# Hybrid layer: forgetting and ALiBi attention, mLSTM, gated merge, output projection

A Trainium2 kernel in Tile, and a series of changes to it. Each change is traced through the code, then its result is given.

The kernel normalises 512 tokens of width 1024, transposes them into `h_hi` and `h_lo`, and computes each large projection as three float32r matmuls on high and low parts. Weights are streamed in units of 256 columns (`w_out` in quarters of 512 columns) through `queue`, while `weave` places the attention or mLSTM steps of one branch between the projection matmuls of the next. `gate_rows` computes the forget and input gates once and leaves their rows in DRAM scratch and `a_col`. Each branch's output is gated and added into `merged`, which the output projection multiplies by `w_out` before the residual and the final norm. Tile inserts the waits and slot releases; the PE keeps its written order throughout, and ACT, DVE and Pool keep theirs in the main part of the prologue.

## The inputs

The reference program's inputs, by name, type and shape:

~~~text
x: float32 [1, 512, 1024]
norm_g: float32 [1, 1024]
w_in: float32 [1, 1024, 9232]
fox_b_f: float32 [1, 8]
mlstm_conv_w: float32 [1, 4, 512]
mlstm_b_i: float32 [1, 4]
mlstm_b_f: float32 [1, 4]
mlstm_head_g: float32 [1, 512]
w_branch: float32 [1, 3, 512, 1024]
w_out: float32 [1, 1024, 1024]
final_norm_g: float32 [1024]
~~~

## The kernel

This version passes the check below.

~~~python
from contextlib import ExitStack
import concourse.bass as bass
import concourse.tile as tile
from concourse import mybir
from concourse.masks import make_identity
from concourse._compat import with_exitstack
F32 = mybir.dt.float32
F32R = mybir.dt.float32r
AF = mybir.ActivationFunctionType
ALU = mybir.AluOpType
PSUM = bass.MemoryType.PSUM
DRAM = bass.MemoryType.DRAM
P = 128
S = 512
D = 1024
NB = S // P
KD = D // P
HD = 64
BW = 512
KB = BW // P
UC = 256
EPS = 1e-6
NEG = -1e30
BIG = 3e38
W_RAW = 2
W_SPLIT = 3
AHEAD = 3
FETCH = 5
UNIT = 6 * KD * S
A_Q, A_K, A_V, A_Z, A_F = 0, 512, 1024, 1536, 2048
B_Q, B_K, B_V, B_Z = 2056, 2568, 3080, 3592
C_QK, C_V, C_O, C_Z, C_I, C_F = 4104, 4616, 5128, 5640, 6152, 6156
GATES = 6160
R_CF, R_CI, R_AF = 0, 32, 64
LO = 8
NR = R_AF + 8
@with_exitstack
def hybrid_kernel(ctx: ExitStack, tc: tile.TileContext, x, norm_g, w_in, fox_b_f, mlstm_conv_w,
                  mlstm_b_i, mlstm_b_f, mlstm_head_g, w_branch, w_out, final_norm_g, out):
    nc = tc.nc
    x, out = x[0], out[0]
    w_in_v = w_in[0].rearrange("(k p) c -> p k c", p=P)
    w_out_v = w_out[0].rearrange("(k p) c -> p k c", p=P)
    w_br_v = [w_branch[0, n].rearrange("(k p) c -> p k c", p=P) for n in range(3)]
    const = ctx.enter_context(tc.tile_pool(name="const", bufs=1))
    hn_pool = ctx.enter_context(tc.tile_pool(name="hn", bufs=1))
    wpool = ctx.enter_context(tc.tile_pool(name="w", bufs=1))
    ypool = ctx.enter_context(tc.tile_pool(name="y", bufs=1))
    ev = ctx.enter_context(tc.tile_pool(name="ev", bufs=4))
    small = ctx.enter_context(tc.tile_pool(name="small", bufs=8))
    dram = ctx.enter_context(tc.tile_pool(name="scratch", bufs=1, space=DRAM))
    ps_pj = ctx.enter_context(tc.tile_pool(name="ps_pj", bufs=3, space=PSUM))
    ps_s = ctx.enter_context(tc.tile_pool(name="ps_s", bufs=2, space=PSUM))
    ps_t = ctx.enter_context(tc.tile_pool(name="ps_t", bufs=2, space=PSUM))
    ps_o = ctx.enter_context(tc.tile_pool(name="ps_o", bufs=1, space=PSUM))
    def split(hi, lo, src, scale=1.0):
        nc.scalar.activation(hi, src, AF.Copy, scale=scale)
        if scale == 1.0:
            nc.vector.tensor_tensor(lo, src, hi.bitcast(F32), ALU.subtract)
        else:
            nc.vector.scalar_tensor_tensor(lo, src, scale, hi.bitcast(F32), op0=ALU.mult, op1=ALU.subtract)
    class Unit:
        def __init__(self, view, c0, nk=KD, pool=None):
            self.view, self.c0, self.nk, self.pool = view, c0, nk, pool
            self.halves = [None] * (nk // 4)
            self.raws = [None] * (nk // 4)
        def fetch(self, h):
            raw = wpool.tile([P, 4, UC], F32, name="w_raw", bufs=W_RAW)
            nc.sync.dma_start(raw, self.view[:, 4 * h:4 * h + 4, self.c0:self.c0 + UC])
            self.raws[h] = raw
        def load(self, h, eng=None):
            if self.halves[h] is not None:
                return
            if self.raws[h] is None:
                self.fetch(h)
            pool, bufs = (self.pool or split_pool)[0]
            raw = self.raws[h]
            hi = pool.tile([P, 4, UC], F32R, name="w_hi", bufs=bufs)
            lo = pool.tile([P, 4, UC], F32R, name="w_lo", bufs=bufs)
            nc.scalar.activation(hi, raw, AF.Copy)
            (eng or nc.vector).tensor_tensor(lo, raw, hi.bitcast(F32), ALU.subtract)
            self.halves[h] = hi, lo
    class Quarter(Unit):
        def __init__(self, c, q, pool=None):
            super().__init__(w_out_v, c * BW, 4, pool)
            self.q = q
        def fetch(self, h):
            raw = wpool.tile([P, 4, UC], F32, name="w_raw", bufs=W_RAW)
            nc.sync.dma_start(raw.rearrange("p (k a) c -> p k (a c)", k=2),
                              self.view[:, 2 * self.q:2 * self.q + 2, self.c0:self.c0 + BW])
            self.raws[h] = raw
        def wide(self):
            return [t.rearrange("p (k a) c -> p k (a c)", k=2) for t in self.halves[0]]
    split_pool = [(wpool, W_SPLIT)]
    fin_pool = []
    queue = []
    look = [1, 1]
    def ahead(u, h):
        i = queue.index((u, h))
        for w, hw in queue[i:i + look[0]]:
            w.load(hw)
        for w, hw in queue[i + look[0]:i + look[1]]:
            if w.raws[hw] is None:
                w.fetch(hw)
    def proj_cols(u, act_hi, act_lo, evac):
        banks = [ps_pj.tile([P, S], F32, name="pj") for _ in range(2)]
        for h in range(u.nk // 4):
            ahead(u, h)
            hi, lo = u.halves[h]
            for b in range(2):
                cs = slice(b * P, b * P + P)
                bank = banks[b]
                for kk in range(4):
                    k = 4 * h + kk
                    nc.tensor.matmul(bank, hi[:, kk, cs], act_hi(k), start=k == 0, stop=False)
                    nc.tensor.matmul(bank, hi[:, kk, cs], act_lo(k), start=False, stop=False)
                    nc.tensor.matmul(bank, lo[:, kk, cs], act_hi(k), start=False, stop=k == u.nk - 1)
                    if k == u.nk - 1:
                        evac(b, bank)
                    yield 3 * S
    def proj_rows(u, act_hi, act_lo, evac, per=2):
        for tp in range(NB // per):
            bank = ps_pj.tile([P, per, UC], F32, name="pj")
            for t in range(per):
                tb = per * tp + t
                reg = bank[:, t]
                ts_ = slice(tb * P, tb * P + P)
                for h in range(2):
                    ahead(u, h)
                    hi, lo = u.halves[h]
                    for kk in range(4):
                        k = 4 * h + kk
                        nc.tensor.matmul(reg, act_hi(k)[:, ts_], hi[:, kk], start=k == 0, stop=False)
                        nc.tensor.matmul(reg, act_hi(k)[:, ts_], lo[:, kk], start=False, stop=False)
                        nc.tensor.matmul(reg, act_lo(k)[:, ts_], hi[:, kk], start=False, stop=k == KD - 1)
                        if k == KD - 1 and t == per - 1:
                            evac(tp, bank)
                        yield 3 * UC
    def run(*mains):
        for m in mains:
            for _ in m:
                pass
    def weave(mains, total, side, part=1.0):
        done, at = 0, 0
        for m in mains:
            for cost in m:
                at += cost
                while done < len(side) and at * len(side) >= part * total * (done + 1):
                    side[done]()
                    done += 1
        for f in side[done:]:
            f()
    ident = const.tile([P, P], F32, name="ident")
    make_identity(nc, ident)
    mask_q = const.tile([P, P], F32, name="mask_q")
    nc.gpsimd.memset(mask_q, 0.0)
    nc.gpsimd.affine_select(out=mask_q, in_=mask_q, pattern=[[-1, P]], compare_op=ALU.is_ge,
                            fill=NEG, base=0, channel_multiplier=1)
    mask_s = const.tile([P, P], F32, name="mask_s")
    nc.gpsimd.memset(mask_s, 0.0)
    nc.gpsimd.affine_select(out=mask_s, in_=mask_s, pattern=[[1, P]], compare_op=ALU.is_ge,
                            fill=NEG, base=0, channel_multiplier=-1)
    alibi = const.tile([P, S], F32, name="alibi")
    nc.gpsimd.iota(alibi, pattern=[[1, S]], base=P - S, channel_multiplier=-1,
                   allow_small_or_imprecise_dtypes=True)
    nc.gpsimd.affine_select(out=alibi, in_=alibi, pattern=[[-1, S]], compare_op=ALU.is_ge,
                            fill=NEG, base=S - P, channel_multiplier=1)
    eps_t = const.tile([P, 1], F32, name="eps_t")
    nc.gpsimd.memset(eps_t, EPS)
    mhalf = const.tile([P, 1], F32, name="mhalf")
    nc.gpsimd.memset(mhalf, -0.5)
    ones_r = const.tile([P, P], F32R, name="ones_r")
    nc.vector.tensor_scalar(ones_r, ident, 0.0, 1.0, op0=ALU.mult, op1=ALU.add)
    h_hi = hn_pool.tile([P, KD, S], F32R, name="h_hi")
    h_lo = hn_pool.tile([P, KD, S], F32R, name="h_lo")
    hh = lambda k: h_hi[:, k]
    hl = lambda k: h_lo[:, k]
    a_col = const.tile([P, NB, 4], F32, name="a_col")
    NGV = KB + 4 * KB
    gv = const.tile([P, NGV], F32, name="gv")
    gv4 = const.tile([P, KB], F32, name="gv4")
    scr = dram.tile([16, S], F32, name="scr")
    scr_r = dram.tile([4, S], F32, name="scr_r")
    merged = hn_pool.tile([P, KD, S], F32, name="merged")
    phase = ExitStack()
    att = phase.enter_context(tc.tile_pool(name="att", bufs=1))
    def new_bias():
        return att.tile([P, S], F32, name="bias", bufs=4)
    b_f = const.tile([NR, 1], F32, name="b_f")
    nc.vector.memset(b_f, 0.0)
    w_f = const.tile([P, KD, 16], F32, name="w_f")
    ctx.enter_context(tc.manual_schedule(engines={mybir.EngineType.PE}))
    def gate_rows():
        w_fs = att.tile([P, KD, P], F32R, name="pth", bufs=2)
        nc.vector.tensor_scalar(w_fs, h_hi[:, :, S - P:S].bitcast(F32), 0.0, None, op0=ALU.mult)
        for c, r, n in ((0, R_CF, 4), (4, R_CI, 4), (8, R_AF, 8)):
            split(w_fs[:, :, r:r + n], w_fs[:, :, r + LO:r + LO + n], w_f[:, :, c:c + n])
        fps = ps_pj.tile([P, S], F32, name="pj")
        for k in range(KD):
            nc.tensor.matmul(fps, w_fs[:, k], hh(k), start=k == 0, stop=False)
            nc.tensor.matmul(fps, w_fs[:, k], hl(k), start=False, stop=k == KD - 1)
        pre, shifted, lg, ones_s = (new_bias() for _ in range(4))
        cum = ev.tile([P, S], F32, name="ev")
        nc.scalar.activation(pre, fps, AF.Copy)
        nc.sync.dma_start(shifted[0:NR], pre[LO:LO + NR])
        nc.vector.scalar_tensor_tensor(pre[0:NR], pre[0:NR], b_f, shifted[0:NR], op0=ALU.add, op1=ALU.add)
        nc.scalar.activation(lg[0:NR], pre[0:NR], AF.Abs)
        nc.scalar.activation(lg[0:NR], lg[0:NR], AF.Exp, scale=-1.0)
        nc.scalar.activation(lg[0:NR], lg[0:NR], AF.Ln, bias=1.0)
        nc.vector.scalar_tensor_tensor(lg[0:NR], pre[0:NR], 0.0, lg[0:NR], op0=ALU.min, op1=ALU.subtract)
        nc.gpsimd.memset(ones_s, 1.0)
        nc.vector.tensor_tensor_scan(cum[0:NR], ones_s[0:NR], lg[0:NR], 0.0, op0=ALU.mult, op1=ALU.add)
        af = slice(R_AF, R_AF + 8)
        nc.scalar.activation(lg[af], cum[af], AF.Copy, scale=-1.0)
        nc.sync.dma_start(scr[0:8], lg[af])
        a_row, nm, em = shifted[0:4], ones_s[0:4], lg[0:4]
        nc.scalar.activation(a_row, pre[R_CI:R_CI + 4], AF.Copy)
        nc.vector.tensor_tensor(a_row, a_row, cum[0:4], ALU.subtract)
        nc.vector.tensor_tensor_scan(nm, a_row, a_row, 0.0, op0=ALU.max, op1=ALU.max)
        nc.vector.tensor_scalar(nm, nm, -1.0, None, op0=ALU.mult)
        nc.sync.dma_start(scr[8:12], nm)
        nc.vector.tensor_tensor(em, nm, cum[0:4], ALU.subtract)
        nc.scalar.activation(em, em, AF.Exp)
        nc.sync.dma_start(scr[12:16], em)
        def columns():
            aps = ps_o.tile([P, S], F32, name="po")
            for b in range(NB):
                nc.tensor.transpose(aps[:, 4 * b:4 * b + 4], a_row[:, b * P:(b + 1) * P], ident[0:4, 0:4])
            nc.vector.tensor_copy(a_col, aps[:, 0:4 * NB].rearrange("p (b h) -> p b h", h=4))
        return columns
    def rows(e):
        return slice(HD * e, HD * e + HD), slice(HD - HD * e, P - HD * e)
    def make_q(src, scale, name):
        res = []
        for e in range(2):
            r, o = rows(e)
            t = stk.tile([P, S], F32R, name=name)
            nc.scalar.activation(t[r], src[r], AF.Copy, scale=scale)
            nc.vector.scalar_tensor_tensor(t[o], src[r], scale, t[r].bitcast(F32),
                                           op0=ALU.mult, op1=ALU.subtract)
            res.append(t)
        return res
    def make_k(src, scale, name):
        res = []
        for e in range(2):
            r, o = rows(e)
            th = stk.tile([P, S], F32R, name=name + "h")
            tl = stk.tile([P, S], F32R, name=name + "l")
            nc.scalar.activation(th[r], src[r], AF.Copy, scale=scale)
            nc.vector.scalar_tensor_tensor(tl[r], src[r], scale, th[r].bitcast(F32),
                                           op0=ALU.mult, op1=ALU.subtract)
            nc.sync.dma_start(th[o].bitcast(F32), th[r].bitcast(F32))
            nc.sync.dma_start(tl[o].bitcast(F32), tl[r].bitcast(F32))
            res.append((th, tl))
        return res
    def silu2(bank, tag="zs"):
        z = att.tile([P, S], F32, name=tag, bufs=4)
        t = ev.tile([P, S], F32, name="ev")
        nc.scalar.activation(t, bank, AF.Tanh, scale=0.5)
        nc.vector.scalar_tensor_tensor(z, t, 1.0, bank, op0=ALU.add, op1=ALU.mult)
        return z
    def new_y():
        return (ypool.tile([P, S], F32R, name="y_hi", bufs=6),
                ypool.tile([P, S], F32R, name="y_lo", bufs=6))
    class Group:
        def __init__(self, g, cq, ck, cv, cz, bias, ys):
            self.g, self.bias, self.ys = g, bias, ys
            self.q, self.k, self.z = [], [], []
            self.u = {n: Unit(w_in_v, c + g * UC) for n, c in (("q", cq), ("k", ck), ("v", cv), ("z", cz))}
        def units(self, order):
            return [self.u[n] for n in order]
        def mains(self, order):
            return [getattr(self, "proj_" + n)() for n in order]
        def proj_q(self):
            def evac(b, bank):
                self.q += make_q(bank, HD ** -0.5, "sq_")
            yield from proj_cols(self.u["q"], hh, hl, evac)
        def proj_k(self):
            def evac(b, bank):
                self.k += make_k(bank, 1.0, "sk_")
            yield from proj_cols(self.u["k"], hh, hl, evac)
        def proj_z(self):
            yield from proj_cols(self.u["z"], hh, hl, lambda b, bank: self.z.append(silu2(bank)))
        def proj_v(self):
            self.v = att.tile([P, NB, 2, 2 * P], F32R, name="v", bufs=2)
            def evac(tp, bank):
                src = bank.rearrange("p t (r a b) -> p (t r) a b", r=2, b=HD)
                v = self.v[:, 2 * tp:2 * tp + 2].rearrange("p t r c -> p (t r) c")
                hi = v.rearrange("p r (a b) -> p r a b", b=HD)[:, :, 0:4:3, :]
                lo = v[:, :, HD:3 * HD].rearrange("p r (a b) -> p r a b", b=HD)
                nc.scalar.activation(hi, src, AF.Copy)
                nc.vector.tensor_tensor(lo, src, hi.bitcast(F32), ALU.subtract)
            yield from proj_rows(self.u["v"], hh, hl, evac)
        def scores(self, n):
            h, half = divmod(n, 2)
            if half == 0:
                self.bt = self.bias(4 * self.g + h)
            whole, diag = self.bt
            kh, kl = self.k[h]
            self.pr[n] = []
            for i in (2 * half, 2 * half + 1):
                w = (i + 1) * P
                sp = ps_s.tile([P, S], F32, name="sp")
                qs = self.q[h][:, i * P:(i + 1) * P]
                nc.tensor.matmul(sp[:, :w], qs, kh[:, :w], start=True, stop=False)
                nc.tensor.matmul(sp[:, :w], qs, kl[:, :w], start=False, stop=True)
                pr = (att.tile([P, S], F32, name="pr", bufs=2) if half else
                      att.tile([P, 2 * P], F32, name="pr0", bufs=2))
                nmax = small.tile([P, 1], F32, name="nmax")
                if diag is None:
                    nc.vector.tensor_tensor_reduce(pr[:, :w], sp[:, :w], whole[:, S - w:S], -1.0, BIG,
                                                   ALU.add, ALU.min, nmax)
                else:
                    dmax = small.tile([P, 1], F32, name="dmax") if i else nmax
                    ds_ = slice(w - P, w)
                    nc.vector.tensor_tensor_reduce(pr[:, ds_], sp[:, ds_], diag[:, ds_], -1.0, BIG,
                                                   ALU.add, ALU.min, dmax)
                    if i:
                        nc.vector.tensor_tensor_reduce(pr[:, :w - P], sp[:, :w - P], whole[:, :w - P], -1.0,
                                                       dmax, ALU.add, ALU.min, nmax)
                den = small.tile([P, 1], F32, name="den")
                nc.scalar.activation(pr[:, :w], pr[:, :w], AF.Exp, bias=nmax, scale=-1.0, accum_out=den)
                rden = small.tile([P, 1], F32, name="rden")
                nc.vector.reciprocal(rden, den)
                nc.scalar.activation(pr[:, :w], pr[:, :w], AF.Copy, scale=rden)
                self.pr[n].append(pr)
        def transposes(self, n):
            half = n % 2
            pth = att.tile([P, NB, 2 * P], F32R, name="pth", bufs=2)
            ptl = att.tile([P, NB, 2 * P], F32R, name="ptl", bufs=2)
            for ii, pr in enumerate(self.pr.pop(n)):
                i = 2 * half + ii
                tp = ps_t.tile([P, S], F32, name="pt")
                for j in range(i + 1):
                    nc.tensor.transpose(tp[:, j * P:(j + 1) * P], pr[:, j * P:(j + 1) * P], ident)
                cs = slice(ii * P, ii * P + P)
                split(pth[:, 0:i + 1, cs], ptl[:, 0:i + 1, cs],
                      tp[:, :(i + 1) * P].rearrange("p (j q) -> p j q", q=P))
            self.pt[n] = pth, ptl
        def values(self, n):
            h, half = divmod(n, 2)
            p, e = divmod(h, 2)
            pth, ptl = self.pt.pop(n)
            if half == 0:
                self.po = ps_o.tile([P, S], F32, name="po")
            po = self.po
            last = 2 * half + 1
            for j in range(last + 1):
                o0 = P if j == last else 0
                reg = po[:, half * 2 * P + o0:(half + 1) * 2 * P]
                vj = self.v[:, j, p, e * P:e * P + P]
                nc.tensor.matmul(reg, vj, pth[:, j, o0:], start=j == 0, stop=False)
                nc.tensor.matmul(reg, vj, ptl[:, j, o0:], start=False, stop=j == last)
            if half == 1:
                r, o = rows(e)
                if e == 0:
                    self.comb = ev.tile([P, S], F32, name="ev")
                comb = self.comb
                nc.scalar.activation(comb[r], po[o], AF.Copy)
                nc.vector.tensor_tensor(comb[r], po[r], comb[r], ALU.add)
                if e == 1:
                    nc.vector.scalar_tensor_tensor(comb, comb, 0.5, self.z[p], op0=ALU.mult, op1=ALU.mult)
                    y = new_y()
                    split(y[0], y[1], comb)
                    self.ys.append(y)
        def side(self):
            self.pr, self.pt = {}, {}
            steps = []
            for n in range(10):
                if n < 8:
                    steps.append(lambda n=n: self.scores(n))
                if 0 < n < 9:
                    steps.append(lambda n=n: self.transposes(n - 1))
                if n > 1:
                    steps.append(lambda n=n: self.values(n - 2))
            return steps
    def row_bcast(row):
        t = new_bias()
        nc.sync.dma_start(t, scr[row:row + 1, :].partition_broadcast(P))
        return t
    def add_mask(t, mask):
        d = new_bias()
        nc.gpsimd.tensor_tensor(d.rearrange("p (a b) -> p a b", b=P), t.rearrange("p (a b) -> p a b", b=P),
                                mask[:, None, :].to_broadcast([P, NB, P]), ALU.add)
        return d
    def fox_bias(h):
        whole = row_bcast(h)
        return whole, add_mask(whole, mask_q)
    def moba_bias(h):
        t = new_bias()
        nc.gpsimd.tensor_scalar(t, alibi, 2.0 ** -(h + 1), None, op0=ALU.mult)
        return t, None
    class Merge:
        def __init__(self, n, ys, emit):
            self.ys, self.emit = ys, emit
            self.g = [Unit(w_in_v, GATES + n * D + u * UC) for u in range(D // UC)]
            self.b = [Unit(w_br_v[n], u * UC, KB) for u in range(D // UC)]
        def units(self):
            return [u for pair in zip(self.g, self.b) for u in pair]
        def main(self):
            for u in range(D // UC):
                ts_ = []
                def gate(b, bank):
                    t = ev.tile([P, S], F32, name="ev")
                    nc.scalar.activation(t, bank, AF.Tanh, scale=0.5)
                    ts_.append(t)
                yield from proj_cols(self.g[u], hh, hl, gate)
                yield from proj_cols(self.b[u], lambda k: self.ys[k][0], lambda k: self.ys[k][1],
                                     lambda b, bank: self.emit(2 * u + b, ts_[b], bank))
    def emit_first(d, t, b):
        nc.vector.scalar_tensor_tensor(merged[:, d], t, 1.0, b, op0=ALU.add, op1=ALU.mult)
    def emit_add(d, t, b):
        nc.vector.scalar_tensor_tensor(t, t, 1.0, b, op0=ALU.add, op1=ALU.mult)
        nc.vector.tensor_tensor(merged[:, d], merged[:, d], t, ALU.add)
    class Mlstm:
        def __init__(self, ys):
            self.ys = ys
            self.q, self.k, self.v, self.o, self.z = [], [], [], [], []
            self.u = {n + str(i): Unit(w_in_v, c + i * UC) for i in range(2)
                      for n, c in (("x", C_QK), ("v", C_V), ("o", C_O), ("z", C_Z))}
        def units(self, order):
            return [self.u[n] for n in order]
        def mains(self, order):
            return [getattr(self, "proj_" + n[0])(int(n[1])) for n in order]
        def proj_x(self, i):
            def evac(b, bank):
                blk = 2 * i + b
                wv = lambda j: gv[:, KB + j * KB + blk:KB + j * KB + blk + 1]
                acc = ev.tile([P, S], F32, name="ev")
                nc.scalar.activation(acc, bank, AF.Copy, scale=wv(3))
                for j in (2, 1, 0):
                    sh = 3 - j
                    nc.vector.scalar_tensor_tensor(acc[:, sh:], bank[:, :S - sh], wv(j), acc[:, sh:],
                                                   op0=ALU.mult, op1=ALU.add)
                t = ev.tile([P, S], F32, name="ev")
                nc.scalar.activation(t, acc, AF.Tanh, scale=0.5)
                nc.vector.scalar_tensor_tensor(acc, t, 1.0, acc, op0=ALU.add, op1=ALU.mult)
                if i == 0:
                    self.q += make_k(acc, 0.5, "sk_")
                else:
                    self.k += make_q(acc, 0.5 * HD ** -0.5, "sq_")
            yield from proj_cols(self.u[f"x{i}"], hh, hl, evac)
        def proj_v(self, i):
            v = att.tile([P, NB, 2, 2 * P], F32R, name="v", bufs=2)
            self.v.append(v)
            def evac(tp, bank):
                vt = v[:, 2 * tp:2 * tp + 2].rearrange("p t r c -> p (t r) c")
                split(vt[:, :, 0:P], vt[:, :, P:2 * P], bank.rearrange("p t (r c) -> p (t r) c", r=2))
            yield from proj_rows(self.u[f"v{i}"], hh, hl, evac)
        def proj_o(self, i):
            def evac(b, bank):
                t = att.tile([P, S], F32, name="so", bufs=4)
                nc.scalar.activation(t, bank, AF.Tanh, scale=0.5)
                self.o.append(t)
            yield from proj_cols(self.u[f"o{i}"], hh, hl, evac)
        def proj_z(self, i):
            yield from proj_cols(self.u[f"z{i}"], hh, hl, lambda b, bank: self.z.append(silu2(bank)))
        def weights(self, m):
            h, j = divmod(m, NB)
            if j == 0:
                self.nmb = row_bcast(8 + h)
                self.nmd = add_mask(self.nmb, mask_s)
            nmb, nmd = self.nmb, self.nmd
            qh, ql = self.q[h]
            t0 = j * P
            n = S - t0
            ks = self.k[h][:, t0:t0 + P]
            sp = ps_s.tile([P, S], F32, name="sp")
            nc.tensor.matmul(sp[:, :n], ks, qh[:, t0:], start=True, stop=False)
            nc.tensor.matmul(sp[:, :n], ks, ql[:, t0:], start=False, stop=True)
            w = att.tile([P, S], F32, name="pr", bufs=2)
            bias = a_col[:, j, h:h + 1]
            nc.scalar.activation(w[:, 0:P], nmd[:, t0:t0 + P], AF.Exp, bias=bias)
            if n > P:
                nc.scalar.activation(w[:, P:n], nmb[:, t0 + P:], AF.Exp, bias=bias)
            nc.vector.tensor_tensor(w[:, :n], sp[:, :n], w[:, :n], ALU.mult)
            wh = att.tile([P, S], F32R, name="pth", bufs=2)
            wl = att.tile([P, S], F32R, name="ptl", bufs=2)
            split(wh[:, :n], wl[:, :n], w[:, :n])
            self.w[m] = wh, wl
            if j == 0:
                self.sum = ev.tile([P, S], F32, name="ev")
                nc.gpsimd.tensor_copy(self.sum, w)
            else:
                nc.vector.tensor_tensor(self.sum[:, t0:], self.sum[:, t0:], w[:, :n], ALU.add)
            if j == NB - 1:
                self.sums[h] = (att.tile([P, S], F32R, name="sum_h"), att.tile([P, S], F32R, name="sum_l"))
                split(self.sums[h][0], self.sums[h][1], self.sum)
        def values(self, m):
            h, j = divmod(m, NB)
            t0 = j * P
            n = S - t0
            wh, wl = self.w.pop(m)
            if j == 0:
                self.num = ps_o.tile([P, S], F32, name="po")
            num = self.num
            v = self.v[h // 2]
            vh, vl = v[:, j, h % 2, 0:P], v[:, j, h % 2, P:2 * P]
            nc.tensor.matmul(num[:, t0:], vh, wh[:, :n], start=j == 0, stop=False)
            nc.tensor.matmul(num[:, t0:], vh, wl[:, :n], start=False, stop=False)
            nc.tensor.matmul(num[:, t0:], vl, wh[:, :n], start=False, stop=j == NB - 1)
            if j == NB - 1:
                den = ps_t.tile([P, S], F32, name="pt")
                sh, sl = self.sums.pop(h)
                nc.tensor.matmul(den, ones_r, sh, start=True, stop=False)
                nc.tensor.matmul(den, ones_r, sl, start=False, stop=True)
                nc.scalar.activation(self.dall[32 * h:32 * h + 32], den[32 * h:32 * h + 32], AF.Abs)
                u = self.o[h]
                nc.vector.scalar_tensor_tensor(u, u, 1.0, num, op0=ALU.add, op1=ALU.mult)
                sq = ev.tile([P, S], F32, name="ev")
                nc.scalar.activation(sq, u, AF.Square, scale=0.5)
                self.sq = (att.tile([P, S], F32R, name="pth", bufs=2),
                           att.tile([P, S], F32R, name="ptl", bufs=2))
                split(self.sq[0], self.sq[1], sq)
        def squares(self, h):
            ms = ps_t.tile([P, S], F32, name="pt")
            nc.tensor.matmul(ms, ones_r, self.sq[0], start=True, stop=False)
            nc.tensor.matmul(ms, ones_r, self.sq[1], start=False, stop=True)
            hr = slice(32 * h, 32 * h + 32)
            nc.scalar.activation(self.msall[hr], ms[hr], AF.Copy, scale=1.0 / P)
        def finish(self):
            dall = self.dall
            em_all = new_bias()
            for h in range(4):
                nc.sync.dma_start(em_all[32 * h:32 * h + 32], scr[12 + h:13 + h].partition_broadcast(32))
            nc.vector.tensor_tensor(dall, dall, em_all, ALU.max)
            nc.vector.scalar_tensor_tensor(dall, dall, EPS, dall, op0=ALU.mult, op1=ALU.mult)
            nc.vector.tensor_tensor(dall, dall, self.msall, ALU.add)
            nc.scalar.activation(dall, dall, AF.Sqrt)
            nc.vector.reciprocal(dall, dall)
            for h in range(4):
                nc.sync.dma_start(scr_r[h:h + 1], dall[32 * h:32 * h + 1])
            for h in range(4):
                u = self.o[h]
                r = new_bias()
                nc.sync.dma_start(r, scr_r[h:h + 1].partition_broadcast(P))
                nc.vector.scalar_tensor_tensor(u, u, gv4[:, h:h + 1], self.z[h], op0=ALU.mult, op1=ALU.mult)
                nc.vector.tensor_tensor(u, u, r, ALU.mult)
                y = new_y()
                split(y[0], y[1], u)
                self.ys.append(y)
        def side(self):
            self.w, self.sums = {}, {}
            def start():
                self.dall, self.msall = new_bias(), new_bias()
                self.weights(0)
            steps = [start]
            for m in range(4 * NB):
                h, j = divmod(m, NB)
                if m + 1 < 4 * NB:
                    steps.append(lambda m=m: self.weights(m + 1))
                steps.append(lambda m=m: self.values(m))
                if j == 1 and h:
                    steps.append(lambda h=h: self.squares(h - 1))
            steps += [lambda: None] * 2
            steps.append(lambda: self.squares(3))
            steps.append(self.finish)
            return steps
    ys_a, ys_b, ys_c = [], [], []
    fox = [Group(g, A_Q, A_K, A_V, A_Z, fox_bias, ys_a) for g in range(2)]
    moba = [Group(g, B_Q, B_K, B_V, B_Z, moba_bias, ys_b) for g in range(2)]
    mlstm = Mlstm(ys_c)
    merge_a = Merge(0, ys_a, emit_first)
    merge_c = Merge(2, ys_c, emit_add)
    m_order = ("o0", "o1", "v0", "z0", "x0", "x1", "v1", "z1")
    out_q = [[Quarter(c, q, fin_pool if c == 0 or q == 3 else None) for q in range(4)] for c in range(2)]
    def emit_last(d, t, b):
        emit_add(d, t, b)
        split(m_hi[:, d], m_lo[:, d], merged[:, d], 0.5)
    merge_b = Merge(1, ys_b, emit_last)
    order = (fox[0].units("vqkz") + fox[1].units("vzqk") + mlstm.units(m_order) + merge_a.units()
              + moba[0].units("vqkz") + moba[1].units("vzqk") + merge_c.units())
    mb = merge_b.units()
    order += mb[:4] + out_q[0][:1] + mb[4:6] + out_q[0][1:2] + mb[6:7] + out_q[0][2:3] + mb[7:] + out_q[0][3:]
    order += out_q[1]
    queue += [(u, h) for u in order for h in range(u.nk // 4)]
    def prologue():
        with tc.tile_pool(name="init", bufs=1) as init:
            first, second = fox[0].u["v"], fox[0].u["q"]
            warm = init.tile([P, 1], F32, name="warm")
            idle = init.tile([P, S], F32R, name="idle")
            nc.vector.memset(idle.bitcast(F32), 0.0)
            spin = ps_pj.tile([P, S], F32, name="pj")
            def keep_busy(n):
                for _ in range(n):
                    nc.tensor.matmul(spin, idle[:, 0:P], idle, start=True, stop=True)
            keep_busy(18)
            g_in = init.tile([P, D], F32, name="g_in")
            xs = [init.tile([P, D], F32, name=f"x{t}") for t in range(NB)]
            for t in range(NB):
                nc.sync.dma_start(xs[t], x[t * P:(t + 1) * P])
                if t == 0:
                    nc.sync.dma_start(g_in, norm_g[0].partition_broadcast(P))
                if t < 2:
                    first.fetch(t)
            for h in range(2):
                second.fetch(h)
            gr = init.tile([NGV, P], F32, name="gr")
            nc.sync.dma_start(w_f[:, :, 0:4], w_in_v[:, :, C_F:C_F + 4])
            nc.sync.dma_start(w_f[:, :, 4:8], w_in_v[:, :, C_I:C_I + 4])
            nc.sync.dma_start(w_f[:, :, 8:16], w_in_v[:, :, A_F:A_F + 8])
            nc.sync.dma_start(b_f[R_CF:R_CF + 4], mlstm_b_f.rearrange("o h -> h o"))
            nc.sync.dma_start(b_f[R_CI:R_CI + 4], mlstm_b_i.rearrange("o h -> h o"))
            nc.sync.dma_start(b_f[R_AF:R_AF + 8], fox_b_f.rearrange("o h -> h o"))
            nc.sync.dma_start(gr[0:KB], mlstm_head_g[0].rearrange("(k p) -> k p", p=P))
            nc.sync.dma_start(gr[KB:NGV], mlstm_conv_w[0].rearrange("j (k p) -> (j k) p", p=P))
            ss = init.tile([P, NB], F32, name="ss")
            rstd = init.tile([P, NB], F32, name="rstd")
            def square(t):
                sq = merged[:, 2 * t:2 * t + 2].rearrange("p a b -> p (a b)")
                nc.scalar.activation(sq, xs[t], AF.Square, accum_out=ss[:, t:t + 1])
            def normalise(t):
                st, rt = ss[:, t:t + 1], rstd[:, t:t + 1]
                nc.vector.tensor_scalar(st, st, 1.0 / D, EPS, op0=ALU.mult, op1=ALU.add)
                nc.gpsimd.tensor_tensor(rt, st, mhalf, ALU.pow)
                for c in range(2):
                    hs = slice(c * BW, (c + 1) * BW)
                    nc.vector.scalar_tensor_tensor(xs[t][:, hs], xs[t][:, hs], rt, g_in[:, hs],
                                                   op0=ALU.mult, op1=ALU.mult)
            def transpose(t):
                cs = slice(t * P, (t + 1) * P)
                for kp, (pool, name) in enumerate(((ps_t, "pt"), (ps_s, "sp"))):
                    tp = pool.tile([P, S], F32, name=name)
                    for kk in range(4):
                        k = 4 * kp + kk
                        nc.tensor.transpose(tp[:, kk * P:(kk + 1) * P], xs[t][:, k * P:(k + 1) * P], ident)
                    ks_ = slice(4 * kp, 4 * kp + 4)
                    split(h_hi[:, ks_, cs], h_lo[:, ks_, cs], tp.rearrange("p (k q) -> p k q", q=P))
            proj = fox[0].proj_v()
            def halves_of(n):
                for _ in range(n * KD // 2):
                    next(proj)
            with tc.manual_schedule(engines={mybir.EngineType.Activation, mybir.EngineType.DVE,
                                             mybir.EngineType.Pool}):
                nc.scalar.activation(warm, eps_t, AF.Square)
                square(0)
                normalise(0)
                first.load(0)
                transpose(0)
                keep_busy(2)
                square(1)
                normalise(1)
                halves_of(1)
                first.load(1)
                transpose(1)
                square(2)
                halves_of(1)
                normalise(2)
                square(3)
                halves_of(1)
                normalise(3)
                transpose(2)
                halves_of(1)
                transpose(3)
                second.load(0)
                halves_of(2)
                second.load(1)
                look[:] = AHEAD, FETCH
            gps = ps_o.tile([P, S], F32, name="po")
            nc.tensor.transpose(gps[:, 0:NGV], gr, ident[0:NGV, 0:NGV])
            nc.vector.tensor_copy(gv, gps[:, 0:NGV])
            nc.vector.tensor_scalar(gv4, gv[:, 0:KB], 0.25, None, op0=ALU.mult)
            run(proj)
    prologue()
    stk = phase.enter_context(tc.tile_pool(name="stk", bufs=4))
    a_columns = gate_rows()
    run(*fox[0].mains("qkz"))
    a_columns()
    weave(fox[1].mains("vzqk"), 4 * UNIT, fox[0].side(), 0.85)
    weave(mlstm.mains(m_order), 8 * UNIT, fox[1].side(), 0.6)
    weave([merge_a.main()] + moba[0].mains("vqkz"), 10 * UNIT, mlstm.side(), 0.75)
    weave(moba[1].mains("vzqk"), 4 * UNIT, moba[0].side(), 0.85)
    weave([merge_c.main()], 6 * UNIT, moba[1].side())
    phase.close()
    fin = ctx.enter_context(tc.tile_pool(name="fin", bufs=1))
    fin_pool.append((fin, 4))
    m_hi = fin.tile([P, KD, S], F32R, name="m_hi")
    m_lo = fin.tile([P, KD, S], F32R, name="m_lo")
    xr = fin.tile([P, NB, D], F32, name="xr")
    nc.sync.dma_start(xr, x.rearrange("(t p) d -> p t d", p=P))
    g_bc = fin.tile([P, D], F32, name="g_bc")
    nc.sync.dma_start(g_bc, final_norm_g.partition_broadcast(P))
    run(merge_b.main())
    fss = fin.tile([P, NB, 2], F32, name="fss")
    frs = fin.tile([P, NB], F32, name="frs")
    def out_block(c, tb):
        ts_ = slice(tb * P, tb * P + P)
        bank = ps_pj.tile([P, BW], F32, name="pj")
        for q, w in enumerate(out_q[c]):
            if tb == 0:
                ahead(w, 0)
            hi, lo = w.wide()
            for kk in range(2):
                k = 2 * q + kk
                nc.tensor.matmul(bank, m_hi[:, k, ts_], hi[:, kk], start=k == 0, stop=False)
                nc.tensor.matmul(bank, m_hi[:, k, ts_], lo[:, kk], start=False, stop=False)
                nc.tensor.matmul(bank, m_lo[:, k, ts_], hi[:, kk], start=False, stop=k == KD - 1)
        xt = xr[:, tb, c * BW:(c + 1) * BW]
        nc.vector.tensor_tensor(xt, bank, xt, ALU.add)
        sq = ev.tile([P, S], F32, name="ev")
        nc.scalar.activation(sq, xt, AF.Square, scale=D ** -0.5, accum_out=fss[:, tb, c:c + 1])
        yt = ev.tile([P, S], F32, name="ev") if c else xt
        nc.vector.tensor_tensor(yt, xt, g_bc[:, c * BW:(c + 1) * BW], ALU.mult)
        y_out[c, tb] = yt
    y_out = {}
    def out_rows(tb):
        s1 = frs[:, tb:tb + 1]
        nc.vector.scalar_tensor_tensor(s1, fss[:, tb, 0:1], fss[:, tb, 1:2], eps_t, op0=ALU.add, op1=ALU.add)
        nc.gpsimd.tensor_tensor(s1, s1, mhalf, ALU.pow)
        rows_ = slice(tb * P, tb * P + P)
        for c, eng in ((0, nc.sync), (1, nc.scalar)):
            yt = y_out[c, tb]
            if c:
                nc.scalar.activation(yt, yt, AF.Copy, scale=s1)
            else:
                nc.vector.tensor_scalar(yt, yt, s1, None, op0=ALU.mult)
            eng.dma_start(out[rows_, c * BW:(c + 1) * BW], yt)
    for c in range(2):
        for tb in range(NB):
            out_block(c, tb)
            if c == 0 and tb == 1:
                out_q[1][2].load(0)
            if c:
                out_rows(tb)
_INS = ['x', 'norm_g', 'w_in', 'fox_b_f', 'mlstm_conv_w', 'mlstm_b_i', 'mlstm_b_f', 'mlstm_head_g',
        'w_branch', 'w_out', 'final_norm_g']
_OUTS = [((1, 512, 1024), 'float32')]
def kernel(**inputs):
    import numpy as _np
    import concourse.bacc as _bacc
    import concourse.tile as _tile
    from concourse import mybir as _mybir
    from concourse.bass_utils import run_bass_kernel_spmd as _run
    nc = _bacc.Bacc("TRN2", target_bir_lowering=False, num_devices=1)
    arrays, args = {}, []
    for name in _INS:
        a = _np.ascontiguousarray(inputs[name])
        arrays[f"in_{name}_dram"] = a
        args.append(nc.dram_tensor(f"in_{name}_dram", a.shape, _mybir.dt.from_np(a.dtype), kind="ExternalInput").ap())
    for i, (shape, dtype) in enumerate(_OUTS):
        dt = _mybir.dt.from_np(_np.dtype(dtype))
        args.append(nc.dram_tensor(f"out_{i}_dram", shape, dt, kind="ExternalOutput").ap())
    with _tile.TileContext(nc) as tc:
        hybrid_kernel(tc, *args)
    r = _run(nc, [arrays], core_ids=[0])
    return r.results[0]["out_0_dram"]
~~~

## The check

Each version is built for the chip and then run in the instruction-level simulator with its race detector on. The run must end, and the outputs must be finite and agree with the reference within bounds. A version can fail by a data race (a PSUM bank conflict among them), a semaphore race, a deadlock, NaN or inf, wrong values, a read of memory that it has not written, or a refusal by the build. The simulator fills memory that was never written with NaN and refuses most reads of bytes that still belong to an earlier tile. Tile gives a tile its slot at its first write; tiles of one tag take their slots in the order in which the code first writes them, while other ready work may be reordered; a deadlock over slots is found when the kernel is built.

## Change 1, to the kernel above

~~~diff
--- before.py
+++ after.py
@@ -193,7 +193,7 @@
     def gate_rows():
         w_fs = att.tile([P, KD, P], F32R, name="pth", bufs=2)
         nc.vector.tensor_scalar(w_fs, h_hi[:, :, S - P:S].bitcast(F32), 0.0, None, op0=ALU.mult)
-        for c, r, n in ((0, R_CF, 4), (4, R_CI, 4), (8, R_AF, 8)):
+        for c, r, n in ((4, R_CF, 4), (0, R_CI, 4), (8, R_AF, 8)):
             split(w_fs[:, :, r:r + n], w_fs[:, :, r + LO:r + LO + n], w_f[:, :, c:c + n])
         fps = ps_pj.tile([P, S], F32, name="pj")
         for k in range(KD):
@@ -580,7 +580,7 @@
             warm = init.tile([P, 1], F32, name="warm")
             idle = init.tile([P, S], F32R, name="idle")
             nc.vector.memset(idle.bitcast(F32), 0.0)
-            spin = ps_pj.tile([P, S], F32, name="pj")
+            spin = ps_s.tile([P, S], F32, name="sp")
             def keep_busy(n):
                 for _ in range(n):
                     nc.tensor.matmul(spin, idle[:, 0:P], idle, start=True, stop=True)
~~~

The change swaps the `w_f` column offsets that `gate_rows` copies to `R_CF` and `R_CI`, and it moves `spin` from `ps_pj` to tag `sp` of `ps_s`. Two things are to be checked: whether `w_f` columns 4:8 hold the `C_F` weights and columns 0:4 the `C_I` weights, and whether `spin` and the `sp` tiles of `transpose` fit the two `ps_s` slots.

The loads still read `w_f[:, :, 0:4], w_in_v[:, :, C_F:C_F + 4]` and `w_f[:, :, 4:8], w_in_v[:, :, C_I:C_I + 4]`, so columns 0:4 are forget-gate weights and columns 4:8 input-gate weights. The loop now takes `(4, R_CF, 4), (0, R_CI, 4)`. Rows 0:4 of `fps` therefore carry input-gate products, to which `b_f` adds `mlstm_b_f`, and rows 32:36 carry forget-gate products with `mlstm_b_i`.

The log-sigmoid and the scan then build `cum[0:4]` from the wrong gate, and `a_row` is the forget pre-activation minus that sum. `a_col`, `scr[8:12]` and `scr[12:16]` all derive from these, so the mLSTM weights in `weights` are wrong.

At the second place `ps_s` has two slots. `keep_busy(18)` gives `spin` one and `transpose(0)` takes the other for its `sp`. The `sp` of `transpose(1)` needs the slot of `spin`, whose last write, `keep_busy(2)`, stands between the two transposes in PE order. The slots fit, but `merge_c` adds a wrong branch into `merged`.

Verdict: it gives wrong values.

Result: the version gave wrong values.

~~~text
output 0 (1, 512, 1024): relative error 8.456e-01 (under 2e-2 is asked for); farthest at (0, 495, 769): -10.801924705505371 for 2.499783754348755
~~~

## Change 2, to the kernel above

~~~diff
--- before.py
+++ after.py
@@ -193,7 +193,7 @@
     def gate_rows():
         w_fs = att.tile([P, KD, P], F32R, name="pth", bufs=2)
         nc.vector.tensor_scalar(w_fs, h_hi[:, :, S - P:S].bitcast(F32), 0.0, None, op0=ALU.mult)
-        for c, r, n in ((0, R_CF, 4), (4, R_CI, 4), (8, R_AF, 8)):
+        for c, r, n in ((4, R_CF, 4), (0, R_CI, 4), (8, R_AF, 8)):
             split(w_fs[:, :, r:r + n], w_fs[:, :, r + LO:r + LO + n], w_f[:, :, c:c + n])
         fps = ps_pj.tile([P, S], F32, name="pj")
         for k in range(KD):
@@ -584,20 +584,32 @@
             def keep_busy(n):
                 for _ in range(n):
                     nc.tensor.matmul(spin, idle[:, 0:P], idle, start=True, stop=True)
-            keep_busy(18)
-            g_in = init.tile([P, D], F32, name="g_in")
             xs = [init.tile([P, D], F32, name=f"x{t}") for t in range(NB)]
+            g8, sel = init.tile([KD, P], F32, name="g8"), init.tile([KD, KD, P], F32R, name="sel")
+            g8h, g8l = (init.tile([KD, P], F32R, name=f"g8{c}") for c in "hl")
+            nc.scalar.dma_start(g8, norm_g[0].rearrange("(k p) -> k p", p=P))
             for t in range(NB):
                 nc.sync.dma_start(xs[t], x[t * P:(t + 1) * P])
-                if t == 0:
-                    nc.sync.dma_start(g_in, norm_g[0].partition_broadcast(P))
                 if t < 2:
                     first.fetch(t)
+            g_in = [ps_o.tile([P, BW], F32, name="po"), ps_pj.tile([P, BW], F32, name="pj")]
+            nc.vector.tensor_copy(sel, ident[0:KD, 0:KD, None].to_broadcast([KD, KD, P]))
+            split(g8h, g8l, g8)
+            def spread(c):
+                for kk in range(4):
+                    k = 4 * c + kk
+                    reg = g_in[c][:, kk * P:(kk + 1) * P]
+                    nc.tensor.matmul(reg, sel[:, k], g8h, start=True, stop=False)
+                    nc.tensor.matmul(reg, sel[:, k], g8l, start=False, stop=True)
+            keep_busy(5)
+            spread(0)
+            keep_busy(2)
+            spread(1)
+            keep_busy(1)
             for h in range(2):
                 second.fetch(h)
-            gr = init.tile([NGV, P], F32, name="gr")
-            nc.sync.dma_start(w_f[:, :, 0:4], w_in_v[:, :, C_F:C_F + 4])
-            nc.sync.dma_start(w_f[:, :, 4:8], w_in_v[:, :, C_I:C_I + 4])
+            gr = merged[0:NGV, KD - 1, 0:P]
+            nc.sync.dma_start(w_f[:, :, 0:8], w_in_v[:, :, C_I:C_I + 8])
             nc.sync.dma_start(w_f[:, :, 8:16], w_in_v[:, :, A_F:A_F + 8])
             nc.sync.dma_start(b_f[R_CF:R_CF + 4], mlstm_b_f.rearrange("o h -> h o"))
             nc.sync.dma_start(b_f[R_CI:R_CI + 4], mlstm_b_i.rearrange("o h -> h o"))
@@ -607,7 +619,7 @@
             ss = init.tile([P, NB], F32, name="ss")
             rstd = init.tile([P, NB], F32, name="rstd")
             def square(t):
-                sq = merged[:, 2 * t:2 * t + 2].rearrange("p a b -> p (a b)")
+                sq = merged[:, 0:2].rearrange("p a b -> p (a b)")
                 nc.scalar.activation(sq, xs[t], AF.Square, accum_out=ss[:, t:t + 1])
             def normalise(t):
                 st, rt = ss[:, t:t + 1], rstd[:, t:t + 1]
@@ -615,7 +627,7 @@
                 nc.gpsimd.tensor_tensor(rt, st, mhalf, ALU.pow)
                 for c in range(2):
                     hs = slice(c * BW, (c + 1) * BW)
-                    nc.vector.scalar_tensor_tensor(xs[t][:, hs], xs[t][:, hs], rt, g_in[:, hs],
+                    nc.vector.scalar_tensor_tensor(xs[t][:, hs], xs[t][:, hs], rt, g_in[c],
                                                    op0=ALU.mult, op1=ALU.mult)
             def transpose(t):
                 cs = slice(t * P, (t + 1) * P)
~~~

The change builds the gain in two PSUM tiles by matmuls of `sel` with split `g8`, merges two `w_f` loads, swaps `gate_rows` offsets and puts `gr` in `merged`. Two things are to be checked: whether `spin`, `g_in[1]` and the banks of `proj` fit the three `ps_pj` slots in first-write order, and whether `w_f` columns match the rows `R_CF` and `R_CI`.

The tag `pj` has three slots, and its tiles are first written in this order: `spin` by `keep_busy(5)`, `g_in[1]` by `spread(1)`, the `tp == 0` bank of `proj` in the first `halves_of(1)`, and the `tp == 1` bank in `halves_of(2)`. Only the fourth needs a used slot. The last write to `spin` is the `keep_busy(2)` after `transpose(0)`, earlier in PE order than `halves_of(2)`, so that slot is free. `g_in[1]` keeps its own through `normalise(3)`. `g_in[0]` holds the one `po` slot as long, and the next `po` tile, `gps`, is first written after `transpose(3)`, which itself needs `normalise(3)`.

In `spread`, `sel[:, k]` is one in row `k` and zero elsewhere, so every partition receives row `k` of `g8`, and `g_in[c]` holds the gain for `hs`.

`C_I` is 6152 and `C_F` is 6156, so loading `C_I:C_I + 8` puts input-gate weights in columns 0:4 and forget-gate weights in 4:8. The loop sends 4:8 to `R_CF` and 0:4 to `R_CI`, where `b_f` holds `mlstm_b_f` and `mlstm_b_i`. `gr`, in block 7 of `merged`, lies clear of the `square` scratch `merged[:, 0:2]`.

Verdict: it passes the check.

Result: the version passed the check.

## Change 3, on top of change 2

~~~diff
--- before.py
+++ after.py
@@ -580,7 +580,7 @@
             warm = init.tile([P, 1], F32, name="warm")
             idle = init.tile([P, S], F32R, name="idle")
             nc.vector.memset(idle.bitcast(F32), 0.0)
-            spin = ps_pj.tile([P, S], F32, name="pj")
+            spin = ps_s.tile([P, S], F32, name="sp")
             def keep_busy(n):
                 for _ in range(n):
                     nc.tensor.matmul(spin, idle[:, 0:P], idle, start=True, stop=True)
~~~

The change allocates the warm-up tile `spin` from `ps_s` under tag `sp` in place of `ps_pj` under tag `pj`. Two things are to be checked: whether `g_in[1]` and the banks of `proj` get `ps_pj` slots in the order of their first writes, and whether the last `keep_busy` write to `spin` precedes the first `sp` write that needs its slot in `ps_s`.

`spread(1)` makes the first write to `g_in[1]`, ahead of every step of `proj`. The four `halves_of(1)` calls make 16 steps, all on the `tp == 0` bank, and `halves_of(2)` then opens the `tp == 1` bank. With `spin` elsewhere these are three `pj` tiles for three slots, so none of them waits. The fourth, `fps` in `gate_rows`, follows `run(proj)`. The slot of `g_in[1]` is released after its last reader, `normalise(3)`, which needs `xs[3]`, its statistics and the two gain tiles, and no new `pj` slot.

`ps_s` has two slots. `keep_busy(5)` gives `spin` the first, and the `sp` tile of `transpose(0)` takes the second. The next `sp` tile is first written in `transpose(1)`. The last write to `spin` is the `keep_busy(2)` traced between `transpose(0)` and `transpose(1)`, and the PE keeps its written order. Those matmuls read only `idle`, and no instruction reads `spin`, so its slot is released before `transpose(1)` needs it and no wait closes on itself.

Verdict: it passes the check.

Result: the version passed the check.

## Change 4, to the kernel above

~~~diff
--- before.py
+++ after.py
@@ -493,17 +493,16 @@
             wh, wl = self.w.pop(m)
             if j == 0:
                 self.num = ps_o.tile([P, S], F32, name="po")
-            num = self.num
+                self.den = ps_t.tile([P, S], F32, name="pt")
+            num, den = self.num, self.den
             v = self.v[h // 2]
             vh, vl = v[:, j, h % 2, 0:P], v[:, j, h % 2, P:2 * P]
             nc.tensor.matmul(num[:, t0:], vh, wh[:, :n], start=j == 0, stop=False)
             nc.tensor.matmul(num[:, t0:], vh, wl[:, :n], start=False, stop=False)
             nc.tensor.matmul(num[:, t0:], vl, wh[:, :n], start=False, stop=j == NB - 1)
+            nc.tensor.matmul(den[:, t0:], ones_r, wh[:, :n], start=j == 0, stop=False)
+            nc.tensor.matmul(den[:, t0:], ones_r, wl[:, :n], start=False, stop=j == NB - 1)
             if j == NB - 1:
-                den = ps_t.tile([P, S], F32, name="pt")
-                sh, sl = self.sums.pop(h)
-                nc.tensor.matmul(den, ones_r, sh, start=True, stop=False)
-                nc.tensor.matmul(den, ones_r, sl, start=False, stop=True)
                 nc.scalar.activation(self.dall[32 * h:32 * h + 32], den[32 * h:32 * h + 32], AF.Abs)
                 u = self.o[h]
                 nc.vector.scalar_tensor_tensor(u, u, 1.0, num, op0=ALU.add, op1=ALU.mult)
~~~

The change accumulates `den` across the four `j` steps of `values` from `wh` and `wl`, in place of two final matmuls on the split `self.sum`. Two things are to be checked: whether `den` over its longer life and `ms` of `squares` fit the two `ps_t` slots, and whether the partial-width matmuls, started only at `j == 0`, leave the full column sums in `den`.

`ps_t` has two slots. `den` of head `h` is first written in `values(4h)` and last read by the `AF.Abs` in `values(4h + 3)`. `squares(h - 1)` follows `values(4h + 1)`, so its `ms` takes the other slot. First writes run `den` 0, `den` 1, `ms` 0, `den` 2, `ms` 1, `den` 3, `ms` 2, `ms` 3. Whenever one needs a used slot, the tile two places earlier has had its last reader traced, so at most two are live and no wait points forward.

At `j == 0`, `t0` is 0 and `n` is 512, so the matmul with `start` covers all 512 fp32 columns, one whole bank. The Trainium skill, on "PSUM — Partial Sum Buffer", says such a matmul clears that bank's written-bits and sets them where it writes; later ones without the flag add. `num` and `ms` start in other banks and leave these bits alone.

Step `j` adds `ones_r` times `wh` and `wl` to columns `128j:512`, the same columns that `self.sum[:, t0:]` accumulates, so `den` holds the full key sums.

Verdict: it passes the check.

Result: the version passed the check.

## Change 5, on top of change 3

~~~diff
--- before.py
+++ after.py
@@ -193,7 +193,7 @@
     def gate_rows():
         w_fs = att.tile([P, KD, P], F32R, name="pth", bufs=2)
         nc.vector.tensor_scalar(w_fs, h_hi[:, :, S - P:S].bitcast(F32), 0.0, None, op0=ALU.mult)
-        for c, r, n in ((4, R_CF, 4), (0, R_CI, 4), (8, R_AF, 8)):
+        for c, r, n in ((0, R_CF, 4), (4, R_CI, 4), (8, R_AF, 8)):
             split(w_fs[:, :, r:r + n], w_fs[:, :, r + LO:r + LO + n], w_f[:, :, c:c + n])
         fps = ps_pj.tile([P, S], F32, name="pj")
         for k in range(KD):
~~~

The change makes `gate_rows` copy `w_f` columns 0:4 to `R_CF` and columns 4:8 to `R_CI`, exchanging the two offsets. Two things are to be checked: whether the load of `C_I:C_I + 8` puts the `C_F` weights in columns 0:4 of `w_f`, and whether the rows of `b_f` at `R_CF` and `R_CI` meet the pre-activations of the same gate.

`C_I` is 6152 and `C_F` is 6156. In the version it starts from, one DMA fills `w_f[:, :, 0:8]` from `w_in_v[:, :, C_I:C_I + 8]`, which is columns 6152 to 6159. Columns 0:4 of `w_f` are therefore the input-gate weights and columns 4:8 the forget-gate weights. The loop now reads `(0, R_CF, 4), (4, R_CI, 4)`, so the input-gate weights go to rows 0:4 of `fps` and the forget-gate weights to rows 32:36.

The bias loads place `mlstm_b_f` in `b_f[R_CF:R_CF + 4]` and `mlstm_b_i` in `b_f[R_CI:R_CI + 4]`. Each bias meets the pre-activation of the other gate.

From rows 0:4 the kernel takes a log-sigmoid and scans it into `cum`; from rows 32:36 it copies `a_row` and subtracts `cum[0:4]`. Both are built from the wrong gate, and `a_col`, `scr[8:12]` and `scr[12:16]` carry them into `weights` and `finish`. The exponent `a_row` plus `nm` stays at or below zero for unmasked pairs, so these weights are finite but wrong, and `merge_c` adds the branch to `merged`.

Verdict: it gives wrong values.

Result: the version gave wrong values.

~~~text
output 0 (1, 512, 1024): relative error 8.456e-01 (under 2e-2 is asked for); farthest at (0, 495, 769): -10.801924705505371 for 2.4997873306274414
~~~
